# Layer with two Strassen-Winograd FFNs around an mLSTM and gating mixer

A Trainium2 kernel in Tile, and a series of changes to it. Each change is traced through the code, then its result is given.

The kernel runs an FFN, a mixer (mLSTM plus spatial gating) and a second FFN over 1024 tokens held as two chunks of 512, each stage fed by an RMS norm. Every FFN matmul is a seven-product Strassen-Winograd scheme on hi/lo `F32R` splits: TensorE accumulates in PSUM banks, ScalarE makes the hi casts and table functions, VectorE and GpSimd form differences, and DMA queues stream weights. `run` prepares the operands of `ahead` steps in advance, then alternates `product` and `evac`; activations of `gate_up` go through DRAM tiles `actd` to `down`. Pools with fixed slot counts (among them `big` 14, `xt` 17, `st` 3, `unit` 4 per tag, `ps` 8) hold all tiles, and tiles of one tag get slots in code order. Data dependencies between tiles order the engines, and `after` and `table` add scheduling edges on top.

## The inputs

The reference program's inputs, by name, type and shape:

~~~text
x: float32 [1, 1024, 1024]
ffn1_norm: float32 [1, 1024]
ffn1_w_gate: float32 [1, 1024, 2816]
ffn1_w_up: float32 [1, 1024, 2816]
ffn1_w_down: float32 [1, 2816, 1024]
mix_norm: float32 [1, 1024]
w_in: float32 [1, 1024, 2568]
sgu_ln_g: float32 [1, 512]
sgu_ln_b: float32 [1, 512]
sgu_w: float32 [1, 4, 128, 128]
sgu_b: float32 [1, 4, 128]
conv_w: float32 [1, 4, 512]
conv_b: float32 [1, 512]
igate_b: float32 [1, 4]
fgate_b: float32 [1, 4]
mh_norm: float32 [1, 512]
w_out: float32 [1, 1024, 1024]
ffn2_norm: float32 [1, 1024]
ffn2_w_gate: float32 [1, 1024, 2816]
ffn2_w_up: float32 [1, 1024, 2816]
ffn2_w_down: float32 [1, 2816, 1024]
final_norm: float32 [1024]
~~~

## The kernel

This version passes the check below.

~~~python
from contextlib import ExitStack
import numpy as np
import concourse.bacc as bacc
import concourse.bass as bass
import concourse.tile as tile
from concourse import bass_utils, mybir
from concourse.masks import make_identity
F32 = mybir.dt.float32
F32R = mybir.dt.float32r
AF = mybir.ActivationFunctionType
ALU = mybir.AluOpType
PSUM = bass.MemoryType.PSUM
DRAM = bass.MemoryType.DRAM
P = 128
D = 1024
S = 1024
T = 512
NCH = S // T
KT = D // P
FF = 2816
NF = FF // P
NP = NF // 2
EPS = 1e-6
LNEXP = "natural_log_exp_and_others"
TABLES = {
    AF.Ln: LNEXP,
    AF.Exp: LNEXP,
    AF.Sqrt: "sqrt_and_others",
    AF.Silu: "silu_and_others",
    AF.Sigmoid: "sigmoid_and_others",
    AF.Gelu_apprx_tanh: "gelu_apprx_tanh_and_others",
}
NOSYNC = mybir.DependencyInfo(mybir.DependencyClass.NoSync, mybir.DependencyReason.DATA)
C_W = 32
C_B = 48
M_H = 52
G_B = 56
A_OF = {1: "A11", 2: "A12", 3: "S4", 4: "A22", 5: "S1", 6: "S2", 7: "S3"}
UNITS = ("A11", "A12", "A22", "S1", "S2", "S3", "S4")
GROUPS = ((0, 4), (4, 8), (8, 11))
class Net:
    def __init__(self, ctx, tc, d):
        self.tc, self.nc, self.d = tc, tc.nc, d
        nc = self.nc
        def pool(name, bufs, **kw):
            return ctx.enter_context(tc.tile_pool(name=name, bufs=bufs, **kw))
        self.cp = pool("const", 1)
        self.big = pool("big", 14)
        self.xt = pool("xt", 17)
        self.st = pool("st", 3)
        self.pad = pool("pad", 1)
        self.dp = pool("dram", 1, space=DRAM)
        self.ones = self.cp.tile([P, P], F32R, name="ones")
        one = self.tmp("one", P)
        nc.vector.memset(one, 1.0)
        nc.vector.tensor_copy(self.ones, one)
        self.eps = self.cp.tile([P, 1], F32, name="eps")
        nc.vector.memset(self.eps, EPS)
        self.cols = self.cp.tile([P, d["cols"].shape[1]], F32, name="cols")
        nc.scalar.dma_start(self.cols, d["cols"])
        self.pad.tile([P, 48], F32, name="pad")
        self.ident = self.cp.tile([P, P], F32, name="ident")
        make_identity(nc, self.ident)
        self.mask = self.cp.tile([P, P], F32, name="mask")
        nc.gpsimd.memset(self.mask, 0.0)
        nc.gpsimd.affine_select(
            out=self.mask, in_=self.mask, compare_op=ALU.is_ge, fill=-1e30, base=0, pattern=[[1, P]], channel_multiplier=-1
        )
        self.loaded = None
        self.last_table = None
        self.turn = 0
        self.x = [[None] * KT for _ in range(NCH)]
    def ffn_pools(self, ctx):
        tc = self.tc
        self.rp = ctx.enter_context(tc.tile_pool(name="raw", bufs=5, reuse_waits="tile"))
        self.up = ctx.enter_context(tc.tile_pool(name="unit", bufs=4, reuse_waits="tile"))
        self.ps = ctx.enter_context(tc.tile_pool(name="ps", bufs=8, space=PSUM, reuse_waits="tile"))
    def mix_pools(self, ctx):
        tc = self.tc
        def pool(name, bufs, **kw):
            return ctx.enter_context(tc.tile_pool(name=name, bufs=bufs, reuse_waits="tile", **kw))
        self.rp = pool("mraw", 2)
        self.wp = pool("mw", 8)
        self.mp = pool("mix", 2)
        self.psg = pool("psg", 2, space=PSUM)
        self.psm = pool("psm", 3, space=PSUM)
        self.pss = pool("pss", 1, space=PSUM)
        self.wq = []
        self.wready = {}
        self.wnext = 0
    def tmp(self, name, n=T):
        return self.xt.tile([P, T + 16], F32, tag="t", name=name)[:, 0:n]
    def after(self, ins, other):
        self.tc.add_manual_dep(ins.ins, other, NOSYNC, reason="not before its place")
    def table(self, out, in_, func, **kw):
        nc, tc = self.nc, self.tc
        name = TABLES[func]
        chain = []
        if name != self.loaded:
            self.loaded = name
            if name == LNEXP:
                chain.append(nc.scalar.preload_act_table_set(name))
        chain.append(nc.scalar.activation(out, in_, func, **kw))
        for ins in chain:
            if self.last_table is not None:
                tc.add_manual_dep(ins.ins, self.last_table, NOSYNC, reason="one table at a time")
            self.last_table = ins.ins.name
    def mm3(self, out, terms, start=True, stop=True):
        nc = self.nc
        n = len(terms)
        for i, (wh, wl, hh, hl) in enumerate(terms):
            nc.tensor.matmul(out, wh, hh, start=start and i == 0, stop=False, skip_group_check=True)
            nc.tensor.matmul(out, wh, hl, start=False, stop=False, skip_group_check=True)
            ins = nc.tensor.matmul(out, wl, hh, start=False, stop=stop and i == n - 1, skip_group_check=True)
        return ins
    def square(self, x, acc, pst):
        nc = self.nc
        if acc is None:
            acc = self.st.tile([P, T], F32, tag="s", name="acc")
            nc.scalar.activation(acc, x, AF.Square)
        else:
            sq = pst("sq")
            nc.scalar.activation(sq, x, AF.Square)
            nc.vector.tensor_add(acc, sq, acc)
        return acc
    def rstd(self, acc, hl, pst, pin=True):
        nc = self.nc
        hi, lo = hl[:, 0], hl[:, 1]
        nc.scalar.copy(hi, acc)
        nc.vector.tensor_sub(lo, acc, hi.bitcast(F32))
        ps = pst("stat")
        for i, a in enumerate((hi, lo)):
            ins = nc.tensor.matmul(ps, self.ones, a, start=i == 0, stop=i == 1)
            if i == 0 and pin:
                self.tc.keep_in_program_order(ins)
        r = self.st.tile([P, T], F32, tag="s", name="rstd")
        q = self.st.tile([P, T], F32, tag="s", name="rsq")
        self.table(r, ps, AF.Ln, bias=self.eps, scale=1.0 / D)
        self.table(r, r, AF.Exp, scale=-0.5)
        nc.vector.tensor_mul(q, r, r)
        nc.vector.scalar_tensor_tensor(q, ps, D * EPS, q, op0=ALU.add, op1=ALU.mult)
        nc.vector.tensor_scalar(q, q, -0.5 / D, 1.5, op0=ALU.mult, op1=ALU.add)
        nc.vector.tensor_mul(r, r, q)
        return r
    def fpsum(self, name):
        return self.ps.tile([P, T], F32, tag="ps", name=name)
    def unit(self, name, tag=None):
        self.turn += 1
        return self.up.tile([P, 2, T], F32R, tag=tag or "uw"[self.turn % 2], name=name)
    def split(self, hi, lo, src, eng=None, after=None):
        nc = self.nc
        cast = nc.scalar.copy(hi, src)
        if after is not None:
            self.after(cast, after)
        (eng or nc.vector).tensor_sub(lo, src, hi.bitcast(F32))
        return cast.ins.name
    def load_x(self, src, k0=0, k1=KT, after=None):
        for c in range(NCH):
            for k in range(KT):
                t = self.tmp(f"x{c}{k}")
                ins = self.nc.sync.dma_start(t, src[c, :, k])
                if after is not None:
                    self.after(ins, after)
                self.x[c][k] = t
    def h_units(self, gcol, r):
        nc = self.nc
        self.h = {
            u: tuple(self.big.tile([P, 4, T], F32R, tag="b", name=f"{u}{s}") for s in ("h", "l")) for u in UNITS
        }
        def put(u, k, src, eng=None):
            self.split(self.h[u][0][:, k], self.h[u][1][:, k], src, eng)
        def norm(c, k):
            x = self.x[c][k]
            g = self.cols[:, gcol + k : gcol + k + 1]
            nc.vector.scalar_tensor_tensor(x, x, g, r[c], op0=ALU.mult, op1=ALU.mult)
            return x
        def first():
            for j, u in enumerate(("A11", "A12")):
                for k in range(4):
                    put(u, k, norm(0, 4 * j + k))
        def second():
            x = self.x
            for k in range(4):
                a11, a12 = x[0][k], x[0][4 + k]
                a21, a22 = norm(1, k), norm(1, 4 + k)
                s1 = s2 = a21
                nc.gpsimd.tensor_add(s1, a21, a22)
                put("S1", k, s1)
                put("A22", k, a22)
                nc.gpsimd.tensor_sub(s2, s1, a11)
                put("S2", k, s2)
                s3, s4 = a11, a12
                nc.gpsimd.tensor_sub(s4, a12, s2)
                put("S4", k, s4)
                nc.gpsimd.tensor_sub(s3, a22, s2)
                put("S3", k, s3)
        return first, second
    def gate_up(self, n):
        nc, d = self.nc, self.d
        self.actd = {
            (u, g): self.dp.tile([q1 - q0, P, T], F32, name=f"act{n}{u}{g}")
            for u in UNITS
            for g, (q0, q1) in enumerate(GROUPS)
        }
        blocks = [(p, m) for p in range(NP) for m in ("g", "u")]
        rows, sil, fence = {}, {}, {}
        early = 3
        def row(b, i):
            p, m = blocks[b]
            if (b, i) not in rows:
                rows[b, i] = self.rp.tile([P, 2, T], F32, tag="r", name=f"r{m}{i}")
                nc.sync.dma_start(rows[b, i].rearrange("p a t -> p (a t)"), d[f"{m}{n}"][2 * p + i])
            return rows[b, i]
        def weight(b, M):
            r0 = row(b, 0)
            if M in (1, 2):
                src = r0[:, M - 1]
            else:
                r1 = row(b, 1)
                if M == 5:
                    src = r1[:, 0]
                    nc.gpsimd.tensor_sub(src, r1[:, 0], r0[:, 0])
                elif M == 6:
                    src = r1[:, 0]
                    nc.gpsimd.tensor_sub(src, r1[:, 1], r1[:, 0])
                elif M == 7:
                    src = r0[:, 0]
                    nc.gpsimd.tensor_sub(src, r1[:, 0], r0[:, 0])
                elif M == 4:
                    src = r0[:, 1]
                    nc.gpsimd.tensor_sub(src, r0[:, 1], r1[:, 0])
                else:
                    src = r1[:, 1]
            w = self.unit("wu")
            name = self.split(w[:, 0], w[:, 1], src, after=fence.get("early"))
            if (b, M) == (early - 1, 2):
                fence["early"] = name
            return w
        bank, part = {}, {}
        place = {1: "X", 6: "X", 7: "X", 4: "X", 5: "Z", 3: "Z", 2: "W"}
        def product(b, M, w):
            ch = place[M]
            new = M in (1, 2, 5)
            if new:
                bank[b, ch] = self.fpsum("p" + ch)
            ps = bank[b, ch]
            hh, hl = self.h[A_OF[M]]
            ins = self.mm3(
                ps, [(w[:, 0, k * P : k * P + P], w[:, 1, k * P : k * P + P], hh[:, k], hl[:, k]) for k in range(4)], start=new
            )
            self.last_mm = ins.ins.name
        def evac(b, M):
            p, m = blocks[b]
            ps = bank[b, place[M]]
            key = {1: "m1", 5: "m5", 6: "u2"}.get(M)
            if key:
                part[b, key] = self.tmp(key)
                nc.scalar.copy(part[b, key], ps)
                return
            if M == 4:
                if m == "g":
                    s = self.tmp("s21")
                    self.table(s, ps, AF.Silu)
                    sil[p, "A21"] = s
                else:
                    s = sil[p, "A21"]
                    nc.vector.tensor_mul(s, ps, s)
                    finish(p)
                return
            key, name = {2: ("m1", "A11"), 3: ("u2", "A12"), 7: ("m5", "A22")}[M]
            t = part.pop((b, key))
            nc.vector.tensor_add(t, ps, t)
            if m == "g":
                self.table(t, t, AF.Silu)
                sil[p, name] = t
            else:
                s = sil[p, name]
                nc.vector.tensor_mul(s, t, s)
                store(p, name, s)
        def store(p, u, t):
            g = next(i for i, (q0, q1) in enumerate(GROUPS) if q0 <= p < q1)
            nc.sync.dma_start(self.actd[u, g][p - GROUPS[g][0]], t)
        def finish(p):
            a11, a12, a21, a22 = (sil.pop((p, q)) for q in ("A11", "A12", "A21", "A22"))
            s1 = a21
            nc.vector.tensor_add(s1, a21, a22)
            store(p, "S1", s1)
            s2, s3, s4 = (self.tmp(q) for q in ("S2", "S3", "S4"))
            nc.vector.tensor_sub(s2, s1, a11)
            store(p, "S2", s2)
            nc.vector.tensor_sub(s3, a22, s2)
            store(p, "S3", s3)
            nc.vector.tensor_sub(s4, a12, s2)
            store(p, "S4", s4)
        steps = [(b, M) for b in range(early) for M in (1, 2)]
        for b in range(len(blocks)):
            if b < early:
                steps += [(b, M) for M in (5, 6, 3, 7)]
            else:
                steps += [(b, 1), (b - 1, 4)] + [(b, M) for M in (2, 5, 6, 3, 7)]
            if b < early - 1:
                steps.append((b, 4))
        steps.append((len(blocks) - 1, 4))
        return steps, weight, product, evac
    def run(self, steps, weight, product, evac, ahead, first=0, then=None, at=()):
        ready = {}
        for i in range(min(ahead, len(steps))):
            ready[i] = weight(*steps[i])
        for i, (b, M) in enumerate(steps):
            product(b, M, ready.pop(i))
            if i >= first:
                evac(b, M)
            elif i == first - 1:
                then()
                for step in steps[:first]:
                    evac(*step)
            if i + ahead < len(steps):
                ready[i + ahead] = weight(*steps[i + ahead])
            for when, what in at:
                if when == (b, M):
                    what()
    def down(self, n, xsrc, hook, order):
        nc, d = self.nc, self.d
        gate = self.last_mm
        quad, strm, bank = {}, {}, {}
        def part(p, i, j):
            if p not in quad:
                quad[p] = (self.big.tile([P, 4, T], F32, tag="b", name="wq"), set())
            t, have = quad[p]
            q = 2 * i + j
            if q not in have:
                have.add(q)
                ins = nc.sync.dma_start(t[:, q], d[f"d{n}"][2 * p + i, :, j * T : j * T + T])
                self.after(ins, gate)
            return t[:, q]
        def stream(M, p):
            u = A_OF[M]
            g = next(i for i, (q0, q1) in enumerate(GROUPS) if q0 <= p < q1)
            q0, q1 = GROUPS[g]
            if (u, g) not in strm:
                t = self.big.tile([P, 4, T], F32, tag="b", name="as")
                ins = nc.sync.dma_start(t[:, 0 : q1 - q0], self.actd[u, g].rearrange("n p t -> p n t"))
                self.after(ins, gate)
                strm[u, g] = t
            return strm[u, g][:, p - q0]
        def units(M, p):
            a = self.unit("au", "u")
            self.split(a[:, 0], a[:, 1], stream(M, p))
            if M == 1:
                src = part(p, 0, 0)
            elif M == 2:
                src = part(p, 1, 0)
            elif M == 5:
                src = part(p, 0, 1)
                nc.gpsimd.tensor_sub(src, src, part(p, 0, 0))
            elif M == 6:
                src = part(p, 0, 1)
                nc.gpsimd.tensor_sub(src, part(p, 1, 1), src)
            elif M == 7:
                src = part(p, 0, 0)
                nc.gpsimd.tensor_sub(src, part(p, 0, 1), src)
            elif M == 4:
                src = part(p, 1, 0)
                nc.gpsimd.tensor_sub(src, src, part(p, 0, 1))
            else:
                src = part(p, 1, 1)
            w = self.unit("wu", "w")
            self.split(w[:, 0], w[:, 1], src)
            return a, w
        place = {1: "X", 6: "X", 7: "X", 4: "X", 5: "Z", 3: "Z", 2: "W"}
        adds = {1: (0, 0), 2: (0, 0), 5: (1, 4), 6: (0, 4), 3: (0, 4), 7: (1, 4), 4: (1, 0)}
        left = {(c, k): 0 for c in range(NCH) for k in range(KT)}
        for M in order:
            c, k0 = adds[M]
            for j in range(4):
                left[c, k0 + j] += 1
        def product(M, p, aw):
            a, w = aw
            ch = place[M]
            new = p == 0 and M in (1, 2, 5)
            for j in range(4):
                if new:
                    bank[ch, j] = self.fpsum("p" + ch)
                s = slice(j * P, j * P + P)
                ins = self.mm3(bank[ch, j], [(w[:, 0, s], w[:, 1, s], a[:, 0], a[:, 1])], start=new, stop=p == NP - 1)
            self.last_mm = ins.ins.name
        def evac(M, p):
            if p < NP - 1:
                return
            c, k0 = adds[M]
            for j in range(4):
                x = self.x[c][k0 + j]
                nc.vector.scalar_tensor_tensor(x, bank[place[M], j], 0.5, x, op0=ALU.mult, op1=ALU.add)
                left[c, k0 + j] -= 1
                if left[c, k0 + j] == 0:
                    hook(c, k0 + j)
        self.load_x(xsrc, after=gate)
        steps = [(M, p) for M in order for p in range(NP)]
        return steps, units, product, evac
    def plan(self, key, src):
        self.wq.append((key, src))
    def prepare(self, upto):
        nc = self.nc
        while self.wnext < min(upto, len(self.wq)):
            key, src = self.wq[self.wnext]
            self.wnext += 1
            raw = self.rp.tile([P, 1024], F32, tag="mr", name="raw")
            nc.sync.dma_start(raw, src)
            hi = self.wp.tile([P, 1024], F32R, tag="w", name="whi")
            if key == "gates":
                h3, r3 = (t.rearrange("p (k m) -> p k m", m=P) for t in (hi, raw))
                nc.scalar.copy(h3[:, :, 0:64], r3[:, :, 0:64])
                nc.vector.tensor_sub(h3[:, :, 64:P], r3[:, :, 64:P], h3[:, :, 0:64].bitcast(F32))
                self.wready[key] = hi
                continue
            lo = self.wp.tile([P, 1024], F32R, tag="w", name="wlo")
            nc.scalar.copy(hi, raw)
            nc.vector.tensor_sub(lo, raw, hi.bitcast(F32))
            self.wready[key] = (hi, lo)
    def weight(self, key, ahead):
        at = next(i for i, (k, _) in enumerate(self.wq) if k == key)
        self.prepare(at + 1 + ahead)
        return self.wready[key]
    def norm(self, c, gcol, r, after=None):
        nc = self.nc
        hi = [self.big.tile([P, 4, T], F32R, tag="b", name=f"hh{c}{j}") for j in range(2)]
        lo = [self.big.tile([P, 4, T], F32R, tag="b", name=f"hl{c}{j}") for j in range(2)]
        for k in range(KT):
            h = self.tmp("hn")
            g = self.cols[:, gcol + k : gcol + k + 1]
            nc.vector.scalar_tensor_tensor(h, self.x[c][k], g, r, op0=ALU.mult, op1=ALU.mult)
            a, b = hi[k // 4][:, k % 4], lo[k // 4][:, k % 4]
            cast = nc.scalar.copy(a, h)
            if after is not None:
                self.after(cast, after)
            eng = nc.vector if k % 2 == 0 else nc.gpsimd
            eng.tensor_sub(b, h, a.bitcast(F32))
        return [(hi[k // 4][:, k % 4], lo[k // 4][:, k % 4]) for k in range(KT)]
    def plan_mix(self):
        d = self.d
        for key in ("qk0", "qk1", "gates", "qk2", "qk3"):
            self.plan(key, d["wg"] if key == "gates" else d["wqk"][int(key[2])])
        for key, n in (("u", 4), ("v", 4), ("o", 4), ("r", 4), ("w", 8)):
            for i in range(n):
                self.plan(f"{key}{i}", d["w" + key][i])
    def block(self, key, c, h, middle=None):
        wh, wl = self.weight(key, 2)
        self.turn += 1
        if key[0] in "uq" and self.turn % 2:
            ps = self.psm.tile([P, T], F32, tag="po", name="pb")
        else:
            ps = self.psg.tile([P, T], F32, tag="pg", name="pg")
        terms = [(wh[:, k * P : k * P + P], wl[:, k * P : k * P + P], *h[c][k]) for k in range(KT)]
        self.mm3(ps, terms[:4], stop=False)
        if middle:
            middle()
        ins = self.mm3(ps, terms[4:], start=False)
        self.log.append(ins.ins.name)
        return ps
    def tokens(self, key, n, h):
        nc = self.nc
        w = [self.weight(f"{key}{i}", 1) for i in range(4)]
        ps = self.psg.tile([P, T], F32, tag="pg", name="pt")
        c, t0 = n // 4, (n % 4) * P
        for k in range(KT):
            wh, wl = (a[:, (k % 2) * T : (k % 2) * T + T] for a in w[k // 2])
            hh, hl = (a[:, t0 : t0 + P] for a in h[c][k])
            nc.tensor.matmul(ps, hh, wh, start=k == 0, stop=False)
            nc.tensor.matmul(ps, hh, wl, start=False, stop=False)
            nc.tensor.matmul(ps, hl, wh, start=False, stop=k == KT - 1)
        return ps
    def rows(self, name):
        return self.big.tile([P, 4, T], F32, tag="b", name=name).rearrange("p (b a) t -> p b (a t)", b=2)
    def gate_rows(self):
        nc = self.nc
        t = self.rows("Rf")
        self.R, self.f = t[:, 0], t[0:4, 1]
        nc.gpsimd.memset(self.R[0:64], 0.0)
    def gate_block(self, c, h):
        nc = self.nc
        gb = self.cols[:, G_B : G_B + 2]
        w = self.weight("gates", 2)
        ps = self.psg.tile([P, T], F32, tag="pg", name="pgate")
        for k in range(KT):
            wk = w[:, k * P : k * P + P]
            nc.tensor.matmul(ps, wk, h[c][k][0], start=k == 0, stop=False)
            nc.tensor.matmul(ps, wk, h[c][k][1], start=False, stop=k == KT - 1)
        cs = slice(c * T, c * T + T)
        def evac():
            for j, row in ((0, self.R[0:4, cs]), (1, self.f[:, cs])):
                nc.vector.tensor_scalar_add(row, ps[32 * j : 32 * j + 4], gb[0:4, j : j + 1])
                nc.vector.tensor_add(row, row, ps[64 + 32 * j : 68 + 32 * j])
        return evac
    def gate_math(self):
        nc = self.nc
        R, f = self.R, self.f
        ig = R[0:4]
        ew, lk = self.rows("ew"), self.rows("lk")
        e, w, l, keep = ew[0:4, 0], ew[0:4, 1], lk[0:4, 0], lk[0:4, 1]
        nc.gpsimd.memset(keep, 1.0)
        nc.gpsimd.memset(keep.rearrange("p (n t) -> p n t", t=P)[:, :, 0:1], 0.0)
        nc.scalar.activation(e, f, AF.Abs)
        self.table(e, e, AF.Exp, scale=-1.0)
        nc.vector.tensor_scalar_add(w, e, 1.0)
        self.table(l, w, AF.Ln)
        nc.vector.scalar_tensor_tensor(e, w, -1.0, e, op0=ALU.add, op1=ALU.subtract)
        self.table(w, l, AF.Exp, scale=-1.0)
        nc.vector.tensor_mul(e, e, w)
        nc.vector.tensor_sub(l, l, e)
        nc.vector.scalar_tensor_tensor(f, f, 0.0, l, op0=ALU.min, op1=ALU.subtract)
        b, m = e, w
        nc.vector.tensor_tensor_scan(b, keep, f, 0.0, op0=ALU.mult, op1=ALU.add)
        nc.vector.tensor_tensor_scan(m, f, ig, 0.0, op0=ALU.add, op1=ALU.max)
        nc.vector.tensor_sub(ig, ig, b)
        nc.vector.tensor_sub(f, b, m)
        nc.gpsimd.tensor_scalar_max(R[32:36], m, -88.0)
        self.table(R[32:36], R[32:36], AF.Exp, scale=-1.0)
        m3, f3, l3 = (t.rearrange("p (n t) -> p n t", t=P) for t in (m, f, l))
        mp = self.cp.tile([P, 8, 1], F32, name="mp")[0:4]
        nc.vector.memset(mp[:, 0:1], 0.0)
        nc.vector.tensor_copy(mp[:, 1:8], m3[:, 0:7, P - 1 : P])
        nc.vector.tensor_add(l3, f3, mp.to_broadcast([4, 8, P]))
        self.table(l, l, AF.Exp)
        self.scr = self.dp.tile([2, 4, S], F32, name="scr")
        nc.scalar.dma_start(self.scr[0], f)
        nc.scalar.dma_start(self.scr[1], l)
    def mix(self, h, x1, stats, rest, tail, nstats, nrest):
        nc, d = self.nc, self.d
        self.log = []
        self.gate_rows()
        qkt = [self.rows(f"qk{c}") for c in range(2)]
        qk = [qkt[j // 2][:, j % 2] for j in range(4)]
        halo = [self.mp.tile([P, 3], F32, tag=f"halo{j}", name=f"halo{j}", bufs=1) for j in range(4)]
        def qk_block(j, c, middle=None):
            cw = self.cols[:, C_W + 4 * j : C_W + 4 * j + 4]
            cb = self.cols[:, C_B + j : C_B + j + 1]
            ps = self.block(f"qk{j}", c, h, middle)
            oc = qk[j][:, c * T : c * T + T]
            raw = self.tmp("qkraw", T + 3)
            nc.scalar.copy(raw[:, 3 : T + 3], ps)
            nc.scalar.activation(oc, ps, AF.Identity, bias=cb, scale=cw[:, 3:4])
            if c == 0:
                nc.gpsimd.memset(raw[:, 0:3], 0.0)
                nc.gpsimd.tensor_copy(halo[j], raw[:, T : T + 3])
            else:
                nc.gpsimd.tensor_copy(raw[:, 0:3], halo[j])
            def conv():
                for i in (2, 1, 0):
                    nc.vector.scalar_tensor_tensor(
                        oc, raw[:, i : i + T], cw[:, i : i + 1], oc, op0=ALU.mult, op1=ALU.add
                    )
            return conv
        conv = [qk_block(0, 0), qk_block(1, 0, stats)]
        rest()
        gate = self.gate_block(0, h)
        conv.append(qk_block(2, 0))
        gate()
        for f in conv:
            f()
        conv = [qk_block(0, 1), qk_block(1, 1)]
        gate = self.gate_block(1, h)
        gate()
        self.gate_math()
        for f in conv:
            f()
        qk_block(2, 1)()
        for c in range(NCH):
            qk_block(3, c)()
        u = [self.big.tile([P, 4, T], F32, tag="b", name=f"u{c}") for c in range(NCH)]
        def u_block(j):
            for c in range(NCH):
                ps = self.block(f"u{j}", c, h)
                self.table(u[c][:, j], ps, AF.Gelu_apprx_tanh)
        for j in range(3):
            u_block(j)
        pr = self.psm.tile([P, 8, 36], F32, tag="po", name="rT")
        for n in range(8):
            nc.tensor.transpose(pr[:, n], self.R[0:36, n * P : n * P + P], self.ident[0:36, 0:36])
        rT = self.mp.tile([P, 8, 36], F32, tag="rT", name="rTs", bufs=1)
        nc.vector.tensor_copy(rT, pr)
        u_block(3)
        lnp = [self.tmp(f"lnp{i}") for i in range(2)]
        sgp = [self.tmp(f"sgp{i}").rearrange("p (g t) -> p g t", g=4) for i in range(2)]
        for i in range(2):
            nc.scalar.dma_start(lnp[i], d["ln"][i].partition_broadcast(P))
        nc.scalar.dma_start(sgp[0], d["sgw"])
        nc.scalar.dma_start(sgp[1], d["sgb"].partition_broadcast(P))
        nc.gpsimd.memset(sgp[0][64:128, :, 0:64], 0.0)
        v = []
        mv = self.mp.tile([P, 8, 2], F32, tag="mv", name="mv", bufs=1)
        for n in range(8):
            ps = self.tokens("v", n, h)
            vt = self.tmp("v")
            v.append(vt)
            self.table(vt, ps, AF.Gelu_apprx_tanh)
            st = self.mp.tile([P, 6], F32, tag="bn", name="bn")
            nc.vector.bn_stats(st, vt)
            nc.vector.bn_aggr(mv[:, n], st)
        for j in range(4):
            self.table(qk[j], qk[j], AF.Silu)
            if j >= 2:
                nc.vector.tensor_scalar_mul(qk[j], qk[j], 0.125)
        o0 = self.block("o0", 0, h)
        o1 = self.block("o0", 1, h)
        rs = self.mp.tile([P, 8, 1], F32, tag="rs", name="rs", bufs=1)
        self.table(rs, mv[:, :, 1:2], AF.Sqrt, bias=self.eps)
        nc.vector.reciprocal(rs, rs)
        for n in range(8):
            c, i = n // 4, n % 4
            vt = v[n]
            nc.vector.scalar_tensor_tensor(vt, vt, mv[:, n, 0:1], lnp[0], op0=ALU.subtract, op1=ALU.mult)
            nc.vector.scalar_tensor_tensor(vt, vt, rs[:, n], lnp[1], op0=ALU.mult, op1=ALU.add)
            po = self.psm.tile([P, 4, P], F32, tag="po", name="sgu")
            for g in range(4):
                nc.tensor.matmul(po[:, g], vt[:, g * P : g * P + P], sgp[0][:, g], start=True, stop=True)
            y = self.tmp("sy").rearrange("p (g t) -> p g t", g=4)
            nc.vector.tensor_add(y, po, sgp[1])
            uv = u[c][:, :, i * P : i * P + P]
            nc.gpsimd.tensor_mul(uv, uv, y)
        so = [self.big.tile([P, 4, T], F32, tag="b", name=f"so{c}") for c in range(NCH)]
        for j in range(4):
            for c in range(NCH):
                ps = (o0, o1)[c] if j == 0 else self.block(f"o{j}", c, h)
                self.table(so[c][:, j], ps, AF.Sigmoid)
        abc = [[self.tmp(f"abc{b}{c}") for c in range(NCH)] for b in range(2)]
        for b in range(2):
            for c in range(NCH):
                for hh in range(2):
                    src = self.scr[1, 2 * b + hh, c * T : c * T + T]
                    nc.sync.dma_start(abc[b][c][64 * hh : 64 * hh + 64], src.partition_broadcast(64))
        st = {}
        C = [None] * 9
        def part_a(n):
            s = st[n] = {}
            tk = slice(n * P, n * P + P)
            c, tc = n // 4, slice((n % 4) * P, (n % 4) * P + P)
            nb = self.st.tile([P, 4, P], F32, tag="s", name="nb")
            nc.sync.dma_start(nb, self.scr[0, :, tk].partition_broadcast(P))
            ps = self.tokens("r", n, h)
            va = s["va"] = self.mp.tile([P, 4, P + 1], F32, tag="va", name="va")
            nc.gpsimd.memset(va[:, :, P : P + 1], 1.0)
            nc.scalar.copy(va[:, :, 0:P], ps.rearrange("p (h v) -> p h v", v=P))
            pst = [self.psg.tile([P, 2, P], F32, tag="pu", name=f"pst{i}") for i in range(2)]
            for hd in range(4):
                r = slice(64 * (hd % 2), 64 * (hd % 2) + 64)
                ins = nc.tensor.matmul(
                    pst[hd % 2][:, hd // 2], qk[2 + hd // 2][r, tk], qk[hd // 2][r, tk], start=True, stop=True
                )
                if hd == 0:
                    self.tc.keep_in_program_order(ins)
            E = self.tmp("E").rearrange("p (g t) -> p g t", g=4)
            for hd in range(4):
                nc.vector.scalar_tensor_tensor(
                    E[:, hd], nb[:, hd], rT[:, n, hd : hd + 1], self.mask, op0=ALU.add, op1=ALU.min
                )
            self.table(E, E, AF.Exp)
            W = s["W"] = self.tmp("W").rearrange("p (g t) -> p g t", g=4)
            W2, E2 = (t.rearrange("p (b i) t -> p i b t", i=2) for t in (W, E))
            for i in range(2):
                nc.vector.tensor_mul(W2[:, i], E2[:, i], pst[i])
            if n < 7:
                pk = self.psm.tile([P, 2, P], F32, tag="po", name="pk")
                for b in range(2):
                    nc.tensor.transpose(pk[:, b], qk[2 + b][:, tk], self.ident)
                kE = s["kE"] = self.mp.tile([P, 4, 64], F32, tag="kE", name="kE")
                nc.vector.tensor_mul(
                    kE, pk.rearrange("p b (h e) -> p (b h) e", e=64), E[:, :, P - 1 : P].to_broadcast([P, 4, 64])
                )
            if n > 0:
                qa = s["qa"] = self.mp.tile([P, 2, P], F32, tag="qa", name="qa")
                for b in range(2):
                    nc.gpsimd.tensor_mul(qa[:, b], qk[b][:, tk], abc[b][c][:, tc])
        def part_b(n):
            s = st[n]
            va, W = s["va"], s["W"]
            pn = [self.psm.tile([P, 2, P + 1], F32, tag="po", name="pn") for _ in range(2)]
            for hd in range(4):
                o = pn[hd % 2][:, hd // 2]
                nc.tensor.matmul(o, W[:, hd], va[:, hd], start=True, stop=n == 0)
                if n > 0:
                    r = slice(64 * (hd % 2), 64 * (hd % 2) + 64)
                    nc.tensor.matmul(o, s["qa"][r, hd // 2], C[n][r, hd // 2], start=False, stop=True)
            if n < 7:
                pc = self.psm.tile([P, 2, P + 1], F32, tag="po", name="pc")
                C[n + 1] = self.mp.tile([P, 2, P + 1], F32, tag="C", name="C")
                for hd in range(4):
                    r = slice(64 * (hd % 2), 64 * (hd % 2) + 64)
                    nc.tensor.matmul(pc[r, hd // 2], s["kE"][:, hd], va[:, hd], start=True, stop=True)
                if n == 0:
                    nc.vector.tensor_copy(C[1], pc)
                else:
                    e = (n % 4) * P + P - 1
                    for b in range(2):
                        nc.vector.scalar_tensor_tensor(
                            C[n + 1][:, b], C[n][:, b], abc[b][n // 4][:, e : e + 1], pc[:, b], op0=ALU.mult, op1=ALU.add
                        )
            dn = self.mp.tile([P, 4, 1], F32, tag="dn", name="dn")
            dn2 = dn.rearrange("p (b i) o -> p i b o", i=2)
            for i in range(2):
                nc.scalar.activation(dn2[:, i], pn[i][:, :, P : P + 1], AF.Abs)
            nc.vector.tensor_max(dn, dn, rT[:, n, 32:36].unsqueeze(2))
            nc.vector.reciprocal(dn, dn)
            hh = s["hh"] = self.tmp("hh").rearrange("p (g t) -> p g t", g=4)
            hh2 = hh.rearrange("p (b i) v -> p i b v", i=2)
            for i in range(2):
                nc.vector.tensor_mul(hh2[:, i], pn[i][:, :, 0:P], dn2[:, i].to_broadcast([P, 2, P]))
            sq = self.tmp("hsq").rearrange("p (g t) -> p g t", g=4)
            nc.scalar.activation(sq, hh, AF.Square)
            ss = self.mp.tile([P, 4, 1], F32, tag="ss", name="ss")
            nc.vector.tensor_reduce(ss, sq, axis=mybir.AxisListType.X, op=ALU.add)
            self.table(ss, ss, AF.Ln, bias=self.eps, scale=1.0 / P)
            self.table(ss, ss, AF.Exp, scale=-0.5)
            nc.gpsimd.tensor_mul(hh, hh, ss.to_broadcast([P, 4, P]))
        def part_c(n):
            s = st.pop(n)
            c, t0 = n // 4, (n % 4) * P
            py = self.pss.tile([P, 4, P], F32, tag="st", name="py")
            for hd in range(4):
                nc.tensor.transpose(py[:, hd], s["hh"][:, hd], self.ident)
            for hd in range(4):
                y = so[c][:, hd, t0 : t0 + P]
                mh = self.cols[:, M_H + hd : M_H + hd + 1]
                nc.vector.scalar_tensor_tensor(y, py[:, hd], mh, y, op0=ALU.mult, op1=ALU.mult)
        yh = [None, None]
        def split(c):
            out = []
            for j in range(2):
                hi = self.big.tile([P, 4, T], F32R, tag="b", name=f"yh{c}{j}")
                lo = self.big.tile([P, 4, T], F32R, tag="b", name=f"yl{c}{j}")
                for k in range(4):
                    src = u[c][:, k] if j == 0 else so[c][:, k]
                    nc.scalar.copy(hi[:, k], src)
                    nc.gpsimd.tensor_sub(lo[:, k], src, hi[:, k].bitcast(F32))
                    out.append((hi[:, k], lo[:, k]))
            yh[c] = out
        def w_out(ds, c):
            for k in ds:
                xt = self.tmp("x2")
                ins = nc.sync.dma_start(xt, x1[c, :, k])
                self.after(ins, self.log[-2])
                self.x[c][k] = xt
                ps = self.block(f"w{k}", c, yh)
                nc.vector.tensor_add(xt, ps, xt)
                tail(c, k)
        part_a(0)
        for n in range(7):
            part_a(n + 1)
            part_b(n)
            if n > 0:
                part_c(n - 1)
            if n == 5:
                split(0)
        w_out(range(0, 1), 0)
        part_b(7)
        part_c(6)
        w_out(range(1, 3), 0)
        part_c(7)
        split(1)
        w_out(range(3, 4), 0)
        w_out(range(0, 4), 1)
        w_out(range(4, 8), 0)
        w_out(range(4, 5), 1)
        nstats(0)
        w_out(range(5, 6), 1)
        nrest(0)
        w_out(range(6, 8), 1)
def layer(ctx, tc, d):
    net = Net(ctx, tc, d)
    nc = tc.nc
    r = [None, None]
    def mixst(name):
        return net.pss.tile([P, T], F32, tag="st", name=name)
    def mixsq(name):
        return net.psg.tile([P, T], F32, tag="pu", name=name)
    def mixhl():
        return net.wp.tile([P, 2, T], F32R, tag="w", name="sp")
    def squares(c):
        acc = None
        for k in range(KT):
            acc = net.square(net.x[c][k], acc, net.fpsum)
        return acc
    order = (1, 2, 5, 6, 3, 7, 4)
    x1 = net.dp.tile([NCH, P, KT, T], F32, name="x1")
    x2 = net.dp.tile([NCH, P, KT, T], F32, name="x2")
    with ExitStack() as f1:
        net.ffn_pools(f1)
        net.load_x(d["x"])
        r[0] = net.rstd(squares(0), net.unit("sp"), net.fpsum)
        first, second = net.h_units(0, r)
        first()
        def later():
            r[1] = net.rstd(squares(1), net.unit("sp"), net.fpsum, False)
            second()
        net.run(*net.gate_up(1), ahead=6, first=6, then=later)
        accs = [None, None]
        count = [0, 0]
        h = [None, None]
        def tail(c, k):
            nc.sync.dma_start(x1[c, :, k], net.x[c][k])
            accs[c] = net.square(net.x[c][k], accs[c], net.fpsum)
            count[c] += 1
            if c == 0 and count[c] == KT:
                r[0] = net.rstd(accs[0], net.unit("sp"), net.fpsum)
        def early():
            h[0] = net.norm(0, 8, r[0], net.last_mm)
        net.run(*net.down(1, d["x"], tail, order), ahead=3, at=[((4, 5), early)])
    with ExitStack() as m:
        net.mix_pools(m)
        net.plan_mix()
        def stats1():
            r[1] = net.rstd(accs[1], mixhl(), mixst)
        def rest1():
            h[1] = net.norm(1, 8, r[1])
        accs2 = [None, None]
        def tail2(c, k):
            nc.sync.dma_start(x2[c, :, k], net.x[c][k])
            accs2[c] = net.square(net.x[c][k], accs2[c], mixsq)
        r2 = [None, None]
        h2 = []
        def nstats(c):
            r2[c] = net.rstd(accs2[c], mixhl(), mixst)
        def nrest(c):
            h2.extend(net.h_units(16, r2))
            h2[0]()
        net.mix(h, x1, stats1, rest1, tail2, nstats, nrest)
    with ExitStack() as f2:
        net.ffn_pools(f2)
        def later2():
            r2[1] = net.rstd(accs2[1], net.unit("sp"), net.fpsum, False)
            h2[1]()
        net.run(*net.gate_up(2), ahead=6, first=6, then=later2)
        accs3 = [None, None]
        count3 = [0, 0]
        def tail3(c, k):
            x = net.x[c][k]
            accs3[c] = net.square(x, accs3[c], net.fpsum)
            nc.scalar.activation(x, x, AF.Copy, scale=net.cols[:, 24 + k : 25 + k])
            count3[c] += 1
            if count3[c] == KT:
                rf = net.rstd(accs3[c], net.unit("sp"), net.fpsum)
                for j in range(KT):
                    o = net.x[c][j]
                    (nc.gpsimd if j % 3 == 2 else nc.vector).tensor_mul(o, o, rf)
                    (nc.sync if j % 2 else nc.scalar).dma_start(d["out"][c, :, j], o)
        net.run(*net.down(2, x2, tail3, order), ahead=3)
def blocks(w):
    n = w.shape[1] // P
    return np.ascontiguousarray(w.reshape(KT, P, n, P).transpose(2, 1, 0, 3)).reshape(n, P, D)
def pairs(w):
    return np.ascontiguousarray(w.reshape(4, 2, P, T).transpose(0, 2, 1, 3)).reshape(4, P, D)
def kernel(**inputs):
    a = {k: np.asarray(v) for k, v in inputs.items()}
    arr = {}
    arr["x"] = np.ascontiguousarray(a["x"][0].reshape(NCH, T, KT, P).transpose(0, 3, 2, 1))
    cols = [a[k].reshape(KT, P).T for k in ("ffn1_norm", "mix_norm", "ffn2_norm", "final_norm")]
    cols.append(a["conv_w"][0].reshape(4, 4, P).transpose(2, 1, 0).reshape(P, 16))
    cols.append(a["conv_b"].reshape(4, P).T)
    cols.append(a["mh_norm"].reshape(4, P).T)
    gb = np.zeros((P, 2), np.float32)
    gb[0:4, 0] = a["igate_b"][0]
    gb[0:4, 1] = a["fgate_b"][0]
    cols.append(gb)
    arr["cols"] = np.ascontiguousarray(np.concatenate(cols, axis=1))
    for n in (1, 2):
        arr[f"g{n}"] = blocks(a[f"ffn{n}_w_gate"][0])
        arr[f"u{n}"] = blocks(a[f"ffn{n}_w_up"][0])
        arr[f"d{n}"] = np.ascontiguousarray(a[f"ffn{n}_w_down"][0].reshape(NF, P, D))
    w = a["w_in"][0]
    arr["wu"] = blocks(w[:, 0:512])
    arr["wv"] = pairs(w[:, 512:1024])
    arr["wqk"] = blocks(w[:, 1024:1536])
    arr["wr"] = pairs(w[:, 1536:2048])
    arr["wo"] = blocks(w[:, 2048:2560])
    wg = np.zeros((D, P), np.float32)
    for i in (0, 64):
        wg[:, i : i + 4] = w[:, 2560:2564]
        wg[:, i + 32 : i + 36] = w[:, 2564:2568]
    arr["wg"] = blocks(wg)[0]
    arr["ww"] = blocks(a["w_out"][0])
    arr["ln"] = np.ascontiguousarray(np.stack([a["sgu_ln_g"][0], a["sgu_ln_b"][0]]))
    arr["sgw"] = np.ascontiguousarray(a["sgu_w"][0].transpose(2, 0, 1))
    arr["sgb"] = np.ascontiguousarray(a["sgu_b"][0])
    nc = bacc.Bacc("TRN2", target_bir_lowering=False, num_devices=1)
    d = {k: nc.dram_tensor(k, list(v.shape), F32, kind="ExternalInput").ap() for k, v in arr.items()}
    d["out"] = nc.dram_tensor("out", [NCH, P, KT, T], F32, kind="ExternalOutput").ap()
    with ExitStack() as ctx:
        tc = ctx.enter_context(tile.TileContext(nc))
        layer(ctx, tc, d)
    res = bass_utils.run_bass_kernel_spmd(nc, [arr], core_ids=[0])
    out = np.asarray(res.results[0]["out"])
    return np.ascontiguousarray(out.transpose(0, 3, 2, 1).reshape(1, S, D))
~~~

## The check

Each version is built for the chip and then run in the instruction-level simulator with its race detector on. The run must end, and the outputs must be finite and agree with the reference within bounds. A version can fail by a data race (a PSUM bank conflict among them), a semaphore race, a deadlock, NaN or inf, wrong values, a read of memory that it has not written, or a refusal by the build. The simulator fills memory that was never written with NaN and refuses most reads of bytes that still belong to an earlier tile. Tile gives a tile its slot at its first write; tiles of one tag take their slots in the order in which the code first writes them, while other ready work may be reordered; a deadlock over slots is found when the kernel is built.

## Change 1, to the kernel above

~~~diff
--- before.py
+++ after.py
@@ -48,17 +48,15 @@
         self.big = pool("big", 14)
         self.xt = pool("xt", 17)
         self.st = pool("st", 3)
-        self.pad = pool("pad", 1)
         self.dp = pool("dram", 1, space=DRAM)
         self.ones = self.cp.tile([P, P], F32R, name="ones")
-        one = self.tmp("one", P)
+        one = self.xt.tile([P, P], F32, tag="t", name="one")
         nc.vector.memset(one, 1.0)
         nc.vector.tensor_copy(self.ones, one)
         self.eps = self.cp.tile([P, 1], F32, name="eps")
         nc.vector.memset(self.eps, EPS)
         self.cols = self.cp.tile([P, d["cols"].shape[1]], F32, name="cols")
         nc.scalar.dma_start(self.cols, d["cols"])
-        self.pad.tile([P, 48], F32, name="pad")
         self.ident = self.cp.tile([P, P], F32, name="ident")
         make_identity(nc, self.ident)
         self.mask = self.cp.tile([P, P], F32, name="mask")
@@ -79,9 +77,9 @@
         tc = self.tc
         def pool(name, bufs, **kw):
             return ctx.enter_context(tc.tile_pool(name=name, bufs=bufs, reuse_waits="tile", **kw))
+        self.mp = pool("mix", 2)
         self.rp = pool("mraw", 2)
         self.wp = pool("mw", 8)
-        self.mp = pool("mix", 2)
         self.psg = pool("psg", 2, space=PSUM)
         self.psm = pool("psm", 3, space=PSUM)
         self.pss = pool("pss", 1, space=PSUM)
@@ -89,7 +87,7 @@
         self.wready = {}
         self.wnext = 0
     def tmp(self, name, n=T):
-        return self.xt.tile([P, T + 16], F32, tag="t", name=name)[:, 0:n]
+        return self.xt.tile([P, n], F32, tag="t", name=name)
     def after(self, ins, other):
         self.tc.add_manual_dep(ins.ins, other, NOSYNC, reason="not before its place")
     def table(self, out, in_, func, **kw):
@@ -302,7 +300,7 @@
                 steps.append((b, 4))
         steps.append((len(blocks) - 1, 4))
         return steps, weight, product, evac
-    def run(self, steps, weight, product, evac, ahead, first=0, then=None, at=()):
+    def run(self, steps, weight, product, evac, ahead, first=0, then=None):
         ready = {}
         for i in range(min(ahead, len(steps))):
             ready[i] = weight(*steps[i])
@@ -316,9 +314,6 @@
                     evac(*step)
             if i + ahead < len(steps):
                 ready[i + ahead] = weight(*steps[i + ahead])
-            for when, what in at:
-                if when == (b, M):
-                    what()
     def down(self, n, xsrc, hook, order):
         nc, d = self.nc, self.d
         gate = self.last_mm
@@ -382,8 +377,7 @@
                 if new:
                     bank[ch, j] = self.fpsum("p" + ch)
                 s = slice(j * P, j * P + P)
-                ins = self.mm3(bank[ch, j], [(w[:, 0, s], w[:, 1, s], a[:, 0], a[:, 1])], start=new, stop=p == NP - 1)
-            self.last_mm = ins.ins.name
+                self.mm3(bank[ch, j], [(w[:, 0, s], w[:, 1, s], a[:, 0], a[:, 1])], start=new, stop=p == NP - 1)
         def evac(M, p):
             if p < NP - 1:
                 return
@@ -421,7 +415,7 @@
         at = next(i for i, (k, _) in enumerate(self.wq) if k == key)
         self.prepare(at + 1 + ahead)
         return self.wready[key]
-    def norm(self, c, gcol, r, after=None):
+    def norm(self, c, gcol, r):
         nc = self.nc
         hi = [self.big.tile([P, 4, T], F32R, tag="b", name=f"hh{c}{j}") for j in range(2)]
         lo = [self.big.tile([P, 4, T], F32R, tag="b", name=f"hl{c}{j}") for j in range(2)]
@@ -430,9 +424,7 @@
             g = self.cols[:, gcol + k : gcol + k + 1]
             nc.vector.scalar_tensor_tensor(h, self.x[c][k], g, r, op0=ALU.mult, op1=ALU.mult)
             a, b = hi[k // 4][:, k % 4], lo[k // 4][:, k % 4]
-            cast = nc.scalar.copy(a, h)
-            if after is not None:
-                self.after(cast, after)
+            nc.scalar.copy(a, h)
             eng = nc.vector if k % 2 == 0 else nc.gpsimd
             eng.tensor_sub(b, h, a.bitcast(F32))
         return [(hi[k // 4][:, k % 4], lo[k // 4][:, k % 4]) for k in range(KT)]
@@ -801,9 +793,8 @@
             count[c] += 1
             if c == 0 and count[c] == KT:
                 r[0] = net.rstd(accs[0], net.unit("sp"), net.fpsum)
-        def early():
-            h[0] = net.norm(0, 8, r[0], net.last_mm)
-        net.run(*net.down(1, d["x"], tail, order), ahead=3, at=[((4, 5), early)])
+                h[0] = net.norm(0, 8, r[0])
+        net.run(*net.down(1, d["x"], tail, order), ahead=3)
     with ExitStack() as m:
         net.mix_pools(m)
         net.plan_mix()
~~~

The change gives `tmp` tiles their own width, drops `pad`, opens pool `mix` first, and moves `net.norm(0, 8, r[0])` from `early` into `tail`, removing `at` and `after`. Two things are to be checked: whether every tag `t` slot is wide enough for `qkraw`, and whether the `hh0`/`hl0` tiles can get `big` slots in code order alongside the `wq` and `as` tiles that products 7 and 4 use.

`qkraw` asks for `T + 3` = 515 floats; x tiles and `hn` ask for 512, `one` for 128. A tag's slots take the size of its largest tile, so every `t` slot holds 515 floats, and `conv` reads no column above 2 + 511 = 513. The first place holds.

Chunk 0 gets products 1 and 2 in k 0–3, 6 and 3 in k 4–7. So `count[0]` reaches `KT` in the evacuation of `(3, 10)`, and `norm` there writes `hh00`, `hl00`, `hh01`, `hl01`. Eleven of 14 `b` slots hold `wq` tiles, each read last by `units(4, p)`. Once `units(7, 3)` has returned product 7's first `as` tile, three slots remain. `hh00`, `hl00` and `hh01` hold them for the mixer, and `hl01` waits for a `wq` slot.

`units(7, 4)` needs the next `as` tile, whose first write queues behind `hl01`. Its `au` is never written and product `(7, 4)` never runs. Weight units of `(7, 4)` to `(7, 7)` fill the four `w` slots, so `units(4, 0)`, the first to release a `wq` tile, is never reached.

Verdict: it deadlocks.

Result: the version deadlocked.

~~~text
DeadlockException: Deadlock detected!
Tile va_6523 (needed by I-6524, InstMemset from kernel.py::633) is waiting for a slot of tag 'va' (without tag= or offset=, a tile's tag is its name) of pool 'mix' (bufs=2); all of that tag's slots are held by va_6391, va_6442.
Tile raw_5084 (needed by I-5085, InstDMACopy from kernel.py::402) is waiting for a slot of tag 'mr' of pool 'mraw' (bufs=2); all of that tag's slots are held by raw_5072, raw_5078.
Tile wu_4712 (needed by I-4713, InstTensorCopy from kernel.py::150) is waiting for a slot of tag 'w' of pool 'unit' (bufs=4); all of that tag's slots are held by wu_4634, wu_4653, wu_4672, wu_4691.
[cut]
~~~

## Change 2, to the kernel above

~~~diff
--- before.py
+++ after.py
@@ -48,17 +48,15 @@
         self.big = pool("big", 14)
         self.xt = pool("xt", 17)
         self.st = pool("st", 3)
-        self.pad = pool("pad", 1)
         self.dp = pool("dram", 1, space=DRAM)
         self.ones = self.cp.tile([P, P], F32R, name="ones")
-        one = self.tmp("one", P)
+        one = self.xt.tile([P, P], F32, tag="t", name="one")
         nc.vector.memset(one, 1.0)
         nc.vector.tensor_copy(self.ones, one)
         self.eps = self.cp.tile([P, 1], F32, name="eps")
         nc.vector.memset(self.eps, EPS)
         self.cols = self.cp.tile([P, d["cols"].shape[1]], F32, name="cols")
         nc.scalar.dma_start(self.cols, d["cols"])
-        self.pad.tile([P, 48], F32, name="pad")
         self.ident = self.cp.tile([P, P], F32, name="ident")
         make_identity(nc, self.ident)
         self.mask = self.cp.tile([P, P], F32, name="mask")
@@ -79,9 +77,9 @@
         tc = self.tc
         def pool(name, bufs, **kw):
             return ctx.enter_context(tc.tile_pool(name=name, bufs=bufs, reuse_waits="tile", **kw))
+        self.mp = pool("mix", 2)
         self.rp = pool("mraw", 2)
         self.wp = pool("mw", 8)
-        self.mp = pool("mix", 2)
         self.psg = pool("psg", 2, space=PSUM)
         self.psm = pool("psm", 3, space=PSUM)
         self.pss = pool("pss", 1, space=PSUM)
@@ -89,7 +87,7 @@
         self.wready = {}
         self.wnext = 0
     def tmp(self, name, n=T):
-        return self.xt.tile([P, T + 16], F32, tag="t", name=name)[:, 0:n]
+        return self.xt.tile([P, n], F32, tag="t", name=name)
     def after(self, ins, other):
         self.tc.add_manual_dep(ins.ins, other, NOSYNC, reason="not before its place")
     def table(self, out, in_, func, **kw):
@@ -779,7 +777,7 @@
         for k in range(KT):
             acc = net.square(net.x[c][k], acc, net.fpsum)
         return acc
-    order = (1, 2, 5, 6, 3, 7, 4)
+    order = (2, 1, 5, 6, 3, 7, 4)
     x1 = net.dp.tile([NCH, P, KT, T], F32, name="x1")
     x2 = net.dp.tile([NCH, P, KT, T], F32, name="x2")
     with ExitStack() as f1:
@@ -797,7 +795,7 @@
         h = [None, None]
         def tail(c, k):
             nc.sync.dma_start(x1[c, :, k], net.x[c][k])
-            accs[c] = net.square(net.x[c][k], accs[c], net.fpsum)
+            accs[c] = net.square(net.x[c][k], accs[c], net.tmp if c else net.fpsum)
             count[c] += 1
             if c == 0 and count[c] == KT:
                 r[0] = net.rstd(accs[0], net.unit("sp"), net.fpsum)
~~~

The change gives `tmp` tiles their own width, drops `pad`, opens pool `mix` first, runs product 2 before product 1 in `down`, and puts chunk 1's `sq` tiles of `tail` in `xt`. Two things are to be checked: whether products 1 and 2 read only `wq` parts that no earlier step has overwritten, and whether `xt` has a slot for `sq` beside the sixteen x tiles.

`units(2, p)` splits `part(p, 1, 0)` and `units(1, p)` splits `part(p, 0, 0)`, quarters 2 and 0 of a `wq` tile. The in-place subtractions write quarter 1 at M = 5 and 6, quarter 0 at 7 and quarter 2 at 4, and all four stand after 1 and 2 in `order`. Only product 2 uses `W`; `X` still accumulates 1, 6, 7, 4 and `Z` 5, 3. `W` and `X` take four `ps` slots each, the eight banks the Trainium skill's PSUM page gives. `W` is evacuated at `(2, 10)`, before chunk 0's `sq` tiles and `Z` ask.

`xt` has 17 slots and `load_x` fills 16. Chunk 1's hook first runs at `(7, 10)`: k = 4 writes `acc` in `st`, and k = 5 to 7 take one `sq` each, dead after `nc.vector.tensor_add(acc, sq, acc)`. Slot 17 serves them in turn. `early` follows `(4, 5)`; its `hn` tiles start in that slot, and `norm` is the last reader of each `x[0][k]`, so eight slots come free. The four `sq` tiles of `(4, 10)` find room.

Verdict: it passes the check.

Result: the version passed the check.

## Change 3, on top of change 2

~~~diff
--- before.py
+++ after.py
@@ -336,34 +336,34 @@
             g = next(i for i, (q0, q1) in enumerate(GROUPS) if q0 <= p < q1)
             q0, q1 = GROUPS[g]
             if (u, g) not in strm:
-                t = self.big.tile([P, 4, T], F32, tag="b", name="as")
-                ins = nc.sync.dma_start(t[:, 0 : q1 - q0], self.actd[u, g].rearrange("n p t -> p n t"))
+                strm[u, g] = self.big.tile([P, 4, T], F32, tag="b", name="as")
+            t = strm[u, g][:, p - q0]
+            if (u, "p", p) not in strm:
+                strm[u, "p", p] = t
+                ins = nc.sync.dma_start(t, self.actd[u, g][p - q0])
                 self.after(ins, gate)
-                strm[u, g] = t
-            return strm[u, g][:, p - q0]
+            return t
+        source = {1: (0, 0), 2: (1, 0), 5: (0, 1), 6: (0, 1), 7: (0, 0), 4: (1, 0), 3: (1, 1)}
+        def fetch(M, p):
+            stream(M, p)
+            part(p, *source[M])
+            if M == 6:
+                part(p, 1, 1)
+        def diff(M, p):
+            src = part(p, *source[M])
+            if M == 5:
+                nc.gpsimd.tensor_sub(src, src, part(p, 0, 0))
+            elif M == 6:
+                nc.gpsimd.tensor_sub(src, part(p, 1, 1), src)
+            elif M == 7:
+                nc.gpsimd.tensor_sub(src, part(p, 0, 1), src)
+            elif M == 4:
+                nc.gpsimd.tensor_sub(src, src, part(p, 0, 1))
         def units(M, p):
             a = self.unit("au", "u")
             self.split(a[:, 0], a[:, 1], stream(M, p))
-            if M == 1:
-                src = part(p, 0, 0)
-            elif M == 2:
-                src = part(p, 1, 0)
-            elif M == 5:
-                src = part(p, 0, 1)
-                nc.gpsimd.tensor_sub(src, src, part(p, 0, 0))
-            elif M == 6:
-                src = part(p, 0, 1)
-                nc.gpsimd.tensor_sub(src, part(p, 1, 1), src)
-            elif M == 7:
-                src = part(p, 0, 0)
-                nc.gpsimd.tensor_sub(src, part(p, 0, 1), src)
-            elif M == 4:
-                src = part(p, 1, 0)
-                nc.gpsimd.tensor_sub(src, src, part(p, 0, 1))
-            else:
-                src = part(p, 1, 1)
             w = self.unit("wu", "w")
-            self.split(w[:, 0], w[:, 1], src)
+            self.split(w[:, 0], w[:, 1], part(p, *source[M]))
             return a, w
         place = {1: "X", 6: "X", 7: "X", 4: "X", 5: "Z", 3: "Z", 2: "W"}
         adds = {1: (0, 0), 2: (0, 0), 5: (1, 4), 6: (0, 4), 3: (0, 4), 7: (1, 4), 4: (1, 0)}
@@ -777,7 +777,7 @@
         for k in range(KT):
             acc = net.square(net.x[c][k], acc, net.fpsum)
         return acc
-    order = (2, 1, 5, 6, 3, 7, 4)
+    order = (1, 2, 5, 6, 3, 7, 4)
     x1 = net.dp.tile([NCH, P, KT, T], F32, name="x1")
     x2 = net.dp.tile([NCH, P, KT, T], F32, name="x2")
     with ExitStack() as f1:
@@ -795,7 +795,7 @@
         h = [None, None]
         def tail(c, k):
             nc.sync.dma_start(x1[c, :, k], net.x[c][k])
-            accs[c] = net.square(net.x[c][k], accs[c], net.tmp if c else net.fpsum)
+            accs[c] = net.square(net.x[c][k], accs[c], net.fpsum)
             count[c] += 1
             if c == 0 and count[c] == KT:
                 r[0] = net.rstd(accs[0], net.unit("sp"), net.fpsum)
~~~

The change splits `down`'s loading into `stream`, `fetch` and `diff`, loads `as` tiles one slice per DMA, and restores the earlier product order and PSUM `sq` tiles. Two things are to be checked: whether each `as` slice is loaded before `units` splits it, and whether the `wq` part that `units` splits holds the weight combination its product needs.

`units` calls `stream(M, p)`, which makes the `as` tile at the first use of `(u, g)` and, once per `(u, "p", p)`, issues a DMA of `self.actd[u, g][p - q0]` into the slice it returns. That write precedes the split of the same slice in the code, so the split is ordered behind it. The keys differ in length and cannot collide. The first place holds.

All weight subtractions of `down` now stand in `diff`. `down` still returns `steps, units, product, evac`, `run` itself calls no other function of `down`, and neither `fetch` nor `diff` has a caller. Products 1, 2 and 3 want the plain parts (0,0), (1,0), (1,1) and get them. Product 5 wants (0,1) − (0,0) and gets (0,1). Product 6 wants (1,1) − (0,1) + (0,0) and gets (0,1). Product 7 wants (1,1) − (0,1) and gets (0,0). Product 4 wants (1,0) − (1,1) + (0,1) − (0,0) and gets (1,0).

In each `down` only chunk 0, k 0–3, fed by 1 and 2, is summed by the right formula. The other three quarters are not. Every byte read was written, so the values are finite and false.

Verdict: it gives wrong values.

Result: the version gave wrong values.

~~~text
output 0 (1, 1024, 1024): relative error 1.405e+00 (under 2e-2 is asked for); farthest at (0, 93, 1021): 114.08929443359375 for -47.753700256347656
~~~

## Change 4, on top of change 2

~~~diff
--- before.py
+++ after.py
@@ -300,23 +300,18 @@
                 steps.append((b, 4))
         steps.append((len(blocks) - 1, 4))
         return steps, weight, product, evac
-    def run(self, steps, weight, product, evac, ahead, first=0, then=None, at=()):
+    def run(self, steps, weight, product, evac, ahead, at=()):
         ready = {}
         for i in range(min(ahead, len(steps))):
             ready[i] = weight(*steps[i])
         for i, (b, M) in enumerate(steps):
             product(b, M, ready.pop(i))
-            if i >= first:
-                evac(b, M)
-            elif i == first - 1:
-                then()
-                for step in steps[:first]:
-                    evac(*step)
+            evac(b, M)
             if i + ahead < len(steps):
                 ready[i + ahead] = weight(*steps[i + ahead])
-            for when, what in at:
-                if when == (b, M):
-                    what()
+            for j, f in at:
+                if j == i:
+                    f()
     def down(self, n, xsrc, hook, order):
         nc, d = self.nc, self.d
         gate = self.last_mm
@@ -380,8 +375,7 @@
                 if new:
                     bank[ch, j] = self.fpsum("p" + ch)
                 s = slice(j * P, j * P + P)
-                ins = self.mm3(bank[ch, j], [(w[:, 0, s], w[:, 1, s], a[:, 0], a[:, 1])], start=new, stop=p == NP - 1)
-            self.last_mm = ins.ins.name
+                self.mm3(bank[ch, j], [(w[:, 0, s], w[:, 1, s], a[:, 0], a[:, 1])], start=new, stop=p == NP - 1)
         def evac(M, p):
             if p < NP - 1:
                 return
@@ -419,7 +413,7 @@
         at = next(i for i, (k, _) in enumerate(self.wq) if k == key)
         self.prepare(at + 1 + ahead)
         return self.wready[key]
-    def norm(self, c, gcol, r, after=None):
+    def norm(self, c, gcol, r):
         nc = self.nc
         hi = [self.big.tile([P, 4, T], F32R, tag="b", name=f"hh{c}{j}") for j in range(2)]
         lo = [self.big.tile([P, 4, T], F32R, tag="b", name=f"hl{c}{j}") for j in range(2)]
@@ -428,9 +422,7 @@
             g = self.cols[:, gcol + k : gcol + k + 1]
             nc.vector.scalar_tensor_tensor(h, self.x[c][k], g, r, op0=ALU.mult, op1=ALU.mult)
             a, b = hi[k // 4][:, k % 4], lo[k // 4][:, k % 4]
-            cast = nc.scalar.copy(a, h)
-            if after is not None:
-                self.after(cast, after)
+            nc.scalar.copy(a, h)
             eng = nc.vector if k % 2 == 0 else nc.gpsimd
             eng.tensor_sub(b, h, a.bitcast(F32))
         return [(hi[k // 4][:, k % 4], lo[k // 4][:, k % 4]) for k in range(KT)]
@@ -777,7 +769,7 @@
         for k in range(KT):
             acc = net.square(net.x[c][k], acc, net.fpsum)
         return acc
-    order = (2, 1, 5, 6, 3, 7, 4)
+    order = (1, 2, 5, 6, 3, 7, 4)
     x1 = net.dp.tile([NCH, P, KT, T], F32, name="x1")
     x2 = net.dp.tile([NCH, P, KT, T], F32, name="x2")
     with ExitStack() as f1:
@@ -789,19 +781,18 @@
         def later():
             r[1] = net.rstd(squares(1), net.unit("sp"), net.fpsum, False)
             second()
-        net.run(*net.gate_up(1), ahead=6, first=6, then=later)
+        net.run(*net.gate_up(1), ahead=6, at=((5, later),))
         accs = [None, None]
         count = [0, 0]
         h = [None, None]
         def tail(c, k):
             nc.sync.dma_start(x1[c, :, k], net.x[c][k])
-            accs[c] = net.square(net.x[c][k], accs[c], net.tmp if c else net.fpsum)
+            accs[c] = net.square(net.x[c][k], accs[c], net.fpsum)
             count[c] += 1
             if c == 0 and count[c] == KT:
                 r[0] = net.rstd(accs[0], net.unit("sp"), net.fpsum)
-        def early():
-            h[0] = net.norm(0, 8, r[0], net.last_mm)
-        net.run(*net.down(1, d["x"], tail, order), ahead=3, at=[((4, 5), early)])
+                h[0] = net.norm(0, 8, r[0])
+        net.run(*net.down(1, d["x"], tail, order), ahead=3)
     with ExitStack() as m:
         net.mix_pools(m)
         net.plan_mix()
@@ -826,7 +817,7 @@
         def later2():
             r2[1] = net.rstd(accs2[1], net.unit("sp"), net.fpsum, False)
             h2[1]()
-        net.run(*net.gate_up(2), ahead=6, first=6, then=later2)
+        net.run(*net.gate_up(2), ahead=6, at=((5, later2),))
         accs3 = [None, None]
         count3 = [0, 0]
         def tail3(c, k):
~~~

The change makes `run` evacuate every step at once and call `at` entries by step index, with `later` and `later2` at 5, and moves `net.norm(0, 8, r[0])` into `tail`. Two things are to be checked: whether the first six steps' `m1` tiles can get `xt` slots beside the x tiles `second` reads, and whether `hh0`/`hl0` can get `big` slots beside the `wq` tiles.

Step 0, `(0, 1)`, puts `m1` in slot 17 of `xt`; the x tiles hold 16. Block 0 is a gate block, so this tile becomes `sil[0, "A11"]` and lives until `finish(0)`. `(1, 1)` asks for a second `m1`, `(2, 1)` for a third. `second` reads all 16 x tiles and is traced after step 5, so no x slot is free before it runs.

`second` needs `r[1]`. Its `Ln` goes through `table`, which chains each call behind `self.last_table`; the call before it is the `Silu` in the evacuation of `(2, 2)`, and that reads the third `m1`. So the second `m1` waits for an x slot, x slots for `second`, `second` for `Ln`, `Ln` for `Silu`, `Silu` for the third `m1`, and that queues behind the second in tag `t`. The circle is closed.

The second place also fails: `tail` calls `norm` at `(3, 10)` with 11 of 14 `b` slots in `wq` tiles that `units(4, p)` still reads, leaving three for four tiles. Loads of `down` stand behind `gate`, the last `gate_up` matmul, so `xt` stops first.

Verdict: it deadlocks.

Result: the version deadlocked.

~~~text
DeadlockException: Deadlock detected!
Tile m1_304 (needed by I-305, InstTensorCopy from kernel.py::256) is waiting for a slot of tag 't' of pool 'xt' (bufs=17); all of that tag's slots are held by m1_264, x00_98, x01_100, x02_102, x03_104, x04_106, x05_108, x06_110, x07_112, x10_114, x11_116, x12_118, x13_120, x14_122, x15_124, x16_126, x17_128.
Tile wu_522 (needed by I-523, InstTensorCopy from kernel.py::150) is waiting for a slot of tag 'w' of pool 'unit' (bufs=4); all of that tag's slots are held by wu_288, wu_326, wu_366, wu_487.
Tile wu_540 (needed by I-541, InstTensorCopy from kernel.py::150) is waiting for a slot of tag 'u' of pool 'unit' (bufs=4); all of that tag's slots are held by wu_269, wu_306, wu_345, wu_504.
[cut]
~~~
